# A change to a kernel

A Trainium2 kernel in raw Bass. Each change is traced through the code before it is run; then its result is given, and at the end why.

## The inputs

From the reference program:

~~~python
D_MODEL = 1024
BATCH = 1
SEQ = 512
DEPTH = 1
DEC_BATCH = 1
DEC_SEQ = 256
PAST_LEN = 128
D_MIX = D_MODEL
D_ATT = D_MIX // 2
D_CONV = D_MIX - D_ATT
ATT_HEAD_DIM = 64
N_ATT_HEADS = D_ATT // (2 * ATT_HEAD_DIM)
N_MAPS = 2 * N_ATT_HEADS
V_HEAD_DIM = 2 * ATT_HEAD_DIM
CONV_WIDTH = 3
D_IN = 3 * D_ATT + 3 * D_CONV
Q_BLOCK = 128
NUM_BUCKETS = 32
MAX_DISTANCE = 128
N_GROUPS = 4
EXPERTS_PER_GROUP = 4
N_EXPERTS = N_GROUPS * EXPERTS_PER_GROUP
TOP_K_IN_GROUP = 2
D_EXPERT = 256
PLE_DIM = 256
EPS = 1e-6
kernel_name = "hymba_diffattn_shortconv_hmoe_encoder"
_drawn_inputs = setup_inputs
def setup_inputs(seed: int = 0) -> dict:
    key = jax.random.key(seed)
    ks = jax.random.split(key, 26)
    f32 = jnp.float32
    nrm = lambda k, shape, s: jax.random.normal(k, shape, f32) * s
    gain = lambda k, shape: 1.0 + 0.02 * jax.random.normal(k, shape, f32)
    return {
        "x_prompt": nrm(ks[0], (BATCH, SEQ, D_MODEL), 1.0),
        "x_sample": nrm(ks[1], (DEC_BATCH, DEC_SEQ, D_MODEL), 1.0),
        "p_prompt": nrm(ks[2], (DEPTH, BATCH, SEQ, PLE_DIM), 1.0),
        "p_sample": nrm(ks[3], (DEPTH, DEC_BATCH, DEC_SEQ, PLE_DIM), 1.0),
        "norm_mix": gain(ks[4], (DEPTH, D_MODEL)),
        "w_in": nrm(ks[5], (DEPTH, D_MODEL, D_IN), D_MODEL ** -0.5),
        "q_norm": gain(ks[6], (DEPTH, ATT_HEAD_DIM)),
        "k_norm": gain(ks[7], (DEPTH, ATT_HEAD_DIM)),
        "lambda_q1": nrm(ks[8], (DEPTH, ATT_HEAD_DIM), 0.1),
        "lambda_k1": nrm(ks[9], (DEPTH, ATT_HEAD_DIM), 0.1),
        "lambda_q2": nrm(ks[10], (DEPTH, ATT_HEAD_DIM), 0.1),
        "lambda_k2": nrm(ks[11], (DEPTH, ATT_HEAD_DIM), 0.1),
        "attn_sub_norm": gain(ks[12], (DEPTH, V_HEAD_DIM)),
        "conv_w": nrm(ks[13], (DEPTH, CONV_WIDTH, D_CONV), CONV_WIDTH ** -0.5),
        "w_out": nrm(ks[14], (DEPTH, D_MIX, D_MODEL), D_MIX ** -0.5),
        "rel_bias": nrm(ks[15], (NUM_BUCKETS, N_MAPS), 0.1),
        "norm_ffn": gain(ks[16], (DEPTH, D_MODEL)),
        "w_group": nrm(ks[17], (DEPTH, D_MODEL, N_GROUPS), D_MODEL ** -0.5),
        "b_group": nrm(ks[18], (DEPTH, N_GROUPS), 0.01),
        "w_erouter": nrm(ks[19], (DEPTH, D_MODEL, N_EXPERTS), D_MODEL ** -0.5),
        "b_erouter": nrm(ks[20], (DEPTH, N_EXPERTS), 0.01),
        "w_gate_up": nrm(ks[21], (DEPTH, N_EXPERTS, D_MODEL, 2 * D_EXPERT), D_MODEL ** -0.5),
        "w_down": nrm(ks[22], (DEPTH, N_EXPERTS, D_EXPERT, D_MODEL), D_EXPERT ** -0.5),
        "w_ple_proj": nrm(ks[23], (DEPTH, PLE_DIM, D_MODEL), PLE_DIM ** -0.5),
        "w_ple_gate": nrm(ks[24], (DEPTH, D_MODEL, D_MODEL), D_MODEL ** -0.5),
        "ple_norm": gain(ks[25], (DEPTH, D_MODEL)),
    }
def setup_inputs(seed=0):
    import zlib
    import numpy as np
    out = dict(_drawn_inputs(seed))
    spreads = {}
    factors = {'q_norm': 3.594,
     'k_norm': 2.901,
     'lambda_k1': 8.0,
     'lambda_q2': 8.0,
     'attn_sub_norm': 4.706,
     'norm_ffn': 2.847,
     'b_group': 6.245,
     'b_erouter': 5.25,
     'ple_norm': 7.369}
    for name, (base, spread) in spreads.items():
        noise = np.random.default_rng([zlib.crc32(name.encode()), seed]).standard_normal(out[name].shape)
        drawn = base * np.exp(spread * noise) if base else spread * noise
        out[name] = __import__('jax').numpy.asarray(drawn.astype(out[name].dtype))
    for name, factor in factors.items():
        out[name] = (out[name] * factor).astype(out[name].dtype)
    return out
~~~

## The kernel

This version passes the check below. Parts that the changes do not touch are left out, as marked.

~~~python
from contextlib import ExitStack
import numpy as np
import concourse.bass as bass
from concourse import mybir
F32 = mybir.dt.float32
F32R = mybir.dt.float32r
F16 = mybir.dt.float16
I32 = mybir.dt.int32
U32 = mybir.dt.uint32
ALU = mybir.AluOpType
ACT = mybir.ActivationFunctionType
AX_X = mybir.AxisListType.X
P = 128
D = 1024
KD = D // P
SEQS = (512, 256)
TOK = sum(SEQS)
TILES = TOK // P
# ... lines 19 to 33 left out
N = 512
ROUTES = G + E
PAIRS = 2 * TOK
# ... lines 37 to 40 left out
LEVELS = TOK // P
# ... lines 42 to 49 left out
RS = 6
# ... lines 51 to 85 left out
def build(nc, x, xT, pT, w_in, w_out, w_ple, w_moe, w_gate, w_route, gains, cols, rows, rel_bias,
# ... lines 87 to 90 left out
    h2_dram = nc.dram_tensor("h2_rows", (TOK, D), F32, kind="Internal").ap()
    x2_dram = nc.dram_tensor("x2_rows", (TOK, D), F32, kind="Internal").ap()
    y_dram = nc.dram_tensor("moe_rows", (PAIRS, D), F32, kind="Internal").ap()
    ctx = ExitStack()
    with ctx:
        base = 16512
        sizes = dict(W=WS * 8192, RAW=RS * 4096, A=49152, R1=12288, R2=12288, R3=12288, R4=12288,
# ... lines 98 to 110 left out
        W = sb("w_split", [P, WS, 2, 2, N], F32R, "W")
        RAW = sb("w_raw", [P, RS, 2, N], F32, "RAW")
        hTp = sb("h_T_prompt", [P, 2, KD, SEQS[0]], F32R, "A")
        hTs = sb("h_T_sample", [P, 2, KD, SEQS[1]], F32R, "A", 32768)
        xTr = [sb(f"x_T{j}", [P, 2, TOK], F32, r, o_) for j, (r, o_) in enumerate(
# ... lines 116 to 118 left out
        tok_tmp = [sb(f"tok_tmp{i}", [P, N], F32, "TMP", 2048 * i) for i in range(2)]
        sq_tmp = sb("sq_tmp", [P, N], F32, "TMP", 4096)
        cT = sb("c_T", [P, 4, TOK], F32, "R1")
        uT = sb("u_T", [P, 4, TOK], F32, "R2")
        convT = sb("conv_T", [P, 4, TOK], F32, "R1")
        kT = sb("k_T", [P, HEADS, TOK], F32, "R2")
        v = sb("v_tok", [P, TILES, N], F32, "R1")
# ... lines 126 to 139 left out
        conv_hi = [sb(f"mix_conv_hi{i}", [P, 4, P], F32R, r, o_) for i, (r, o_) in enumerate(
            (("RAW", 16384), ("A", 43008), ("A", 40960), ("A", 43008), ("A", 40960), ("A", 43008)))]
# ... lines 142 to 144 left out
        aT = [sb(f"a_T{i}", [P, N], F32, "A", 21504 + 2048 * i) for i in range(2)]
        o_tok = [sb(f"o_tok{i}", [P, N], F32, "A", 25600 + 2048 * i) for i in range(3)]
        s_sb = [[sb(f"s{i}_{m}", [P, N], F32, "TMP", 4096 * i + 2048 * m) for m in range(2)]
                for i in range(2)]
        xr = sb("x_again", [P, D], F32, "RAW")
        x2Ts = [sb("x2_T", [P, KD, P], F32, "RAW", 4096)] * (TILES - 1) + [
            sb("x2_T_last", [P, KD, P], F32, "RAW", 20480)]
        h2 = [sb(f"h2_{i}", [P, D], F32, "RAW", 16384 + 4096 * i) for i in range(2)]
        h2_last = sb("h2_last", [P, D], F32, "RAW", 4096)
# ... lines 154 to 165 left out
        more = [sb(f"w_raw_more{i}", [P, 2, N], F32, "A", o_)
                for i, o_ in enumerate((8192, 36864, 40960, 45056, 0, 4096))]
        room = [sb(f"w_raw_room{i}", [P, 2, N], F32, "R3", 4096 * i) for i in range(6)]
        first_raw = [sb(f"w_raw_first{j}", [P, 2, N], F32, "A", o_)
# ... lines 170 to 181 left out
        yb = [sb("moe_y0", [P, 2, N], F32, "R1", 4096), sb("moe_y1", [P, 2, N], F32, "X")]
        ga = [sb("pick0_0", [P, D], F32, "A", 40960), sb("pick0_1", [P, D], F32, "A", 0)]
        gb = [sb("pick1_0", [P, D], F32, "A", 45056), sb("pick1_1", [P, D], F32, "A", 4096)]
# ... lines 185 to 259 left out
        bank = [ctx.enter_context(nc.psum_tensor(f"bank{i}", [P, N], F32)) for i in range(8)]
# ... lines 261 to 270 left out
        part_ld = [sem(f"part_loaded{j}") for j in range(4)]
        xrow_ld = [sem(f"x_part_loaded{j}") for j in range(3)]
# ... lines 273 to 301 left out
        late_ld, d_hot, pe_tab, d_tab, g_now = (sem(n) for n in (
# ... lines 303 to 319 left out
        pk_ld = [sem(f"picked{i}") for i in range(2)]
# ... lines 321 to 329 left out
        def tk(i):
            return slice(i * P, (i + 1) * P)
# ... lines 332 to 353 left out
        PIECES = [((2 * (i % 2), 0, N), (2 * (i % 2) + 1, N, D)) for i in range(TILES - 1)] + [
            ((2, 0, N), (3, N, N + N // 2), (1, N + N // 2, D))]
        PICKS = (0, 1, 2, 0, 3, 4, 5)
# ... lines 357 to 401 left out
        def raw(u):
            return RAW[:, u % RS], raw_ld[u % RS], u // RS + 1
# ... lines 404 to 420 left out
        def span(i):
            return ((slice(i, i + 1), slice(0, SEQS[0]), 0) if i < 4 else
                    (slice(2 * i - 8, 2 * i - 6), slice(SEQS[0], TOK), 1))
# ... lines 424 to 427 left out
                else:
                    o_, xh, xl = (out[:, (c % 2) * SEQS[1]:(c % 2 + 1) * SEQS[1]], hTs[:, 0, k],
                                  hTs[:, 1, k])
                once = i < 4 or c % 2 == 0
                done = i < 4 or c % 2 == 1
                nc.tensor.matmul(o_, w[:, 0, k % 2, tk(c)], xh, start=first and once, stop=False)
                nc.tensor.matmul(o_, w[:, 0, k % 2, tk(c)], xl, start=False, stop=False)
                ins = nc.tensor.matmul(o_, w[:, 1, k % 2, tk(c)], xh, start=False, stop=last and done)
            return ins
        def keys(i):
            return (0, SEQS[0]) if i < PROMPT_TILES else (SEQS[0], SEQS[1])
        ITEMS = [(0, 0), (0, 1), (1, 0), (2, 0), (3, 0), (1, 1), (2, 1), (3, 1)] + [
            (h, i) for i in range(2, TILES) for h in range(HEADS)]
        NI = len(ITEMS)
        VP = PROMPT_TILES
        V_AT = {1 + j: j for j in range(4)}
        LATE_UNITS = {w: OUT0 + 4 + j for j, w in enumerate((2, 3, 5, 6))}
        LAST_ITEM = [max(w for w in range(NI) if ITEMS[w][1] == i) for i in range(TILES)]
        O_AT = {LAST_ITEM[i] + 2: i for i in range(TILES)}
        CONV_AT = {**{5: (0, 0), 6: (0, 1)},
                   **{9 + 4 * i + half: (i + 1, half) for i in range(4) for half in range(2)}}
        ATT_AT = {7 + 4 * i + half: (i, half) for i in range(TILES - 1) for half in range(2)}
        STAT_AT = {9 + 4 * i: i for i in range(4)}
        H2_AT = {10 + 4 * i: i for i in range(4)}
        SPLIT_AT = {7 + 4 * i: i + 1 for i in range(5)}
        PLE_BANK = ((5, 6), (1, 2), (5, 6), (1, 2), (5, 6), (3, 5))
        ROUTE_AT = {13 + 4 * i: i for i in range(3)}
        TOP_AT = {14 + 4 * i + part: (i, part) for i in range(3) for part in range(3)}
        FIRST_HI = (0, 1, 3, 2)
        block = ctx.enter_context(nc.Block())
        @block.sync
        def _(sp):
            def unit(src, u):
                dst, loaded, _ = raw(u)
                if u >= RS:
                    sp.wait_ge(lo_done, u - RS + 1)
                sp.dma_start(dst, src).then_inc(loaded, 16)
            def x_row(i):
                if i >= 3:
                    sp.wait_ge(a_xq, i - 2)
                elif i == 2:
                    sp.wait_ge(a_xh, 4)
                sp.dma_start(xrow[i % 3][:], x[tk(i)]).then_inc(xrow_ld[i % 3], 16)
            def toeplitz(h):
                src = bass.AP(bias_rows.tensor, 2 * h * P * REL + P,
                              [[REL - 1, P], [P * REL, 2], [1, GW]])
                sp.dma_start(toep[h][:], src).then_inc(toep_ld[h], 16)
# ... lines 475 to 482 stand in the diff
            for i in range(3):
                x_row(i)
            for u in range(4, PLE0):
                if u == 6:
                    for i in range(3, TILES):
                        x_row(i)
                unit(w_in[u] if u < OUT0 else w_out[u - OUT0], u)
                if u == 8:
                    sp.wait_ge(g_xr, 2)
                    with nc.allow_non_contiguous_dma(reason="one value of a token"):
                        sp.dma_start(scale_dram.rearrange("i p -> p i"), x_rstd[:]).then_inc(sc_st, 16)
                    sp.wait_ge(sc_st, 16)
                    for q in range(2):
                        sp.dma_start(rs[q][:], bass.AP(scale_dram.tensor, q * SEQS[0], [[0, P], [1, SEQS[q]]])
                                     ).then_inc(rs_ld, 16)
                if u == 13:
                    sp.wait_ge(g_sum, 2 + len(RUNS))
                    sp.dma_start(bias_dram, bias_sb[:]).then_inc(b_st, 16)
                if u == 15:
                    sp.wait_ge(b_st, 16)
                    sp.dma_start(bias_rows, bass.AP(bias_dram.tensor, 0, [[REL, MAPS], [0, P], [1, REL]])
                                 ).then_inc(b_st, 16)
                if u == 20:
                    sp.dma_start(cl[:], late).then_inc(late_ld, 16)
                    for j in range(2):
                        sp.dma_start(y_dram[j * TOK:j * TOK + P], zeros).then_inc(late_ld, 16)
                    sp.wait_ge(b_st, 32)
                    sp.wait_ge(a_xq, TILES)
                    toeplitz(0)
            sp.wait_ge(pe_acc, TILES * V_B + VP)
            for h in range(1, HEADS):
                toeplitz(h)
            sp.wait_ge(pe_acc, 36)
            sp.dma_start(gain2[:], gains[1]).then_inc(gain2_ld, 16)
            def x_again(i):
                if i == 0:
                    sp.wait_ge(lo_done, PLE0 - 1)
                else:
                    sp.wait_ge(d_x2, 2 * i)
                sp.dma_start(xr[:], x[tk(i)]).then_inc(xr_ld, 16)
            def store_h2(i):
                if i < TILES - 1:
                    sp.wait_ge(d_h2, 2 * i + 2)
                    sp.dma_start(h2_dram[tk(i)], h2[i % 2][:]).then_inc(h_st[i % 2], 16)
                    return
                for half in range(2):
                    c = slice(half * N, (half + 1) * N)
# ... lines 530 to 563 left out
            for j in range(4, 6):
                sp.wait_ge(lo_done, MOE0 + j - RS + 1)
                sp.dma_start(RAW[:, (MOE0 + j) % RS], w_moe[E - 1, j]).then_inc(lp_ld[j], 16)
# ... lines 567 to 575 left out
            moe_unit((3, 3))
            sp.wait_ge(d_route, 1)
            def expert(k):
                ex = sp.value_load(etab[0:1, bass.ds(k, 1)], min_val=0, max_val=E - 1)
                return w_moe[bass.ds(ex, 1)].rearrange("a j p k n -> (a j) p k n")
            def set_unit(src, j):
                sp.dma_start(RAW[:, (MOE0 + j) % RS], src[j]).then_inc(lp_ld[j], 16)
            n = sp.value_load(trips[0:1, 0:1], min_val=1, max_val=OVER_TILES + 1)
            src = expert(0)
            for j in range(4):
                set_unit(src, j)
            for j in range(4, 6):
                sp.wait_ge(lp_lo, j - 3)
                moe_unit((2, j))
            for j in (2, 0):
                sp.wait_ge(lp_lo, {0: 4, 2: 3}[j])
                moe_unit((3, j))
            with sp.Fori(0, n) as i:
                src = expert(i + 1)
                for j in range(4):
                    sp.wait_ge(lp_lo, i * 4 + (j + 5))
                    set_unit(src, j)
                src = expert(i)
                for j in range(4, 6):
                    sp.wait_ge(lp_y, i * 2 + (j - 3))
                    set_unit(src, j)
            for j in range(2):
                moe_unit((5, j))
            sp.wait_ge(pe_gu, 1)
            for j in range(4, 6):
                moe_unit((3, j))
            for j in range(2, 4):
                moe_unit((5, j))
            for j in range(4, 6):
                sp.wait_ge(pe_y, j - 3)
                moe_unit((4, j))
            for u in STREAM:
                if (u[0] > 5 or u in ((5, 4), (5, 5))) and u[0] <= LAST:
                    moe_unit(u)
            for g in range(4):
                moe_unit((LAST + 1, g))
            def x2_again(i):
                sp.wait_ge(lo_done, MOE0 + AT[(LAST - 1 if i < 4 else LAST), i] + 1)
                sp.dma_start(x2[i][:], x2_dram[tk(i)]).then_inc(room_ld[i], 16)
            def pick(q):
                i, b = PICKS[q], (q + 1) % 2
# ... lines 622 to 627 stand in the diff
            sp.wait_ge(y_st[0], 16 * 6)
            sp.wait_ge(y_st[1], 16 * 7)
            sp.wait_ge(lp_done, 1)
            sp.wait_ge(lo_done, MOE0 + AT[LAST - 1, 5] + 1)
            for j in range(2):
                pick_first(j)
            for g in range(4, FIN_UNITS):
                moe_unit((LAST + 1, g))
# ... lines 636 to 642 stand in the diff
            sp.wait_ge(d_hot, TILES)
            sp.dma_start(gain[:], gains[2]).then_inc(gain_ld, 16)
            x2_again(3)
            sp.wait_ge(d_x3, 4)
            pick(3)
            for i in range(TILES):
                if i + 4 < len(PICKS):
                    sp.wait_ge(d_x3, 2 * (i + 3))
                    pick(i + 4)
                if i == 0:
                    for j in range(4, TILES):
                        x2_again(j)
                dst = y_prompt[tk(i)] if i < PROMPT_TILES else y_sample[tk(i - PROMPT_TILES)]
                for q, (_, c0, c1) in enumerate(PIECES[i]):
                    sp.wait_ge(d_out, 2 * i + q + 1)
                    sp.dma_start(dst[:, c0:c1], outb[:, c0:c1]).then_inc(o_st[c0 // N], 16)
            sp.wait_ge(o_st[0], 16 * TILES)
            sp.wait_ge(o_st[1], 16 * (TILES + 1))
        @block.gpsimd
        def _(pool):
            pool.memset(mhalf[:], -0.5).then_inc(g_sum, 1)
            pool.wait_ge(g_sum, 1)
            steps = [1]
            def inv_root(ss, n, e):
                steps[0] += 1
                pool.tensor_scalar(ss, ss, e, None, ALU.add).then_inc(g_sum, 1)
                pool.wait_ge(g_sum, steps[0])
                return pool.tensor_tensor(ss, ss, mhalf[:, 0:n], ALU.pow)
            pool.wait_ge(a_xq, TILES)
            pool.tensor_scalar(x_veps[:], x_rstd[:], EPS, EPS, ALU.add, ALU.mult).then_inc(g_xr, 1)
            inv_root(x_rstd[:], TILES, EPS).then_inc(g_xr, 1)
            pool.wait_ge(c_ld, 16 * 6)
            for k, c0, c1 in RUNS:
                pool.tensor_scalar(bias_sb[:, c0:c1], relb[:, k:k + 1].broadcast_to([MAPS, c1 - c0]),
                                   -1.0, None, ALU.mult).then_inc(g_sum, 1)
            steps[0] += len(RUNS)
            def o_std(i):
                ss = o_ssq[:, HEADS * i:HEADS * (i + 1)]
                pool.wait_ge(a_o, 2 * (LAST_ITEM[i] + 1))
                inv_root(ss, HEADS, VD * EPS).then_inc(g_os, 1)
            def x2_std(i):
                ss = x2_ssq[:, i:i + 1]
                pool.wait_ge(a_x2, i + 1)
                inv_root(ss, 1, EPS).then_inc(g_x2, 1)
            for w in range(NI + 1):
                if w in O_AT:
                    o_std(O_AT[w])
# ... lines 690 to 693 left out
            pool.wait_ge(pe_o, NI)
            pool.memset(xg[0][:], 0.0).then_inc(gch, 1)
            pool.wait_ge(d_p, 1)
            pool.memset(x_first[:], 0.0).then_inc(gch, 1)
            steps[0] += 2
            pool.wait_ge(a_x2, TILES)
            pool.tensor_scalar(x2_part[:], x2_part[:], EPS, None, ALU.add).then_inc(g_sum, 1)
            pool.wait_ge(g_sum, steps[0] - 1)
            pool.wait_ge(a_x2, TILES + 1)
            last = x2_ssq[:, TILES - 1:TILES]
            pool.tensor_tensor(last, last, x2_part[:], ALU.add).then_inc(g_sum, 1)
            pool.wait_ge(g_sum, steps[0])
            pool.tensor_tensor(last, last, mhalf[:, 0:1], ALU.pow).then_inc(g_x2, 1)
            def fetch(buf, rows_, loaded):
                pool.indirect_dma_start(buf[:], None, h2_dram,
                                        bass.IndirectOffsetOnAxis(ap=rows_, axis=0),
                                        bounds_check=TOK - 1, oob_is_err=False).then_inc(loaded, 16)
            def put(buf, rows_, stored):
                pool.indirect_dma_start(y_dram, bass.IndirectOffsetOnAxis(ap=rows_, axis=0),
                                        buf[:].rearrange("p a n -> p (a n)"), None,
                                        bounds_check=PAIRS - 1, oob_is_err=False).then_inc(stored, 16)
            def gather_x(t):
                if t > 2:
                    pool.wait_ge(pe_xt, 2 * (t - 2))
                fetch(x_first if t == 1 else xg[1 + t % 2], src_u[:, t:t + 1], xg_ld[t % 2])
            pool.wait_ge(gch, 2)
            pool.wait_ge(h_st[0], 16 * TILES // 2)
            pool.wait_ge(h_st[1], 16 * (TILES // 2 + 1))
            pool.wait_ge(d_tab, 1)
            fetch(xg[0], src_u[:, LOOP_TILE + 1:LOOP_TILE + 2], lp_xg)
            gather_x(1)
            pool.wait_ge(d_tab, 2)
            pool.tensor_copy(now_d[:], dst_u[:, LOOP_TILE + 1:LOOP_TILE + 2]).then_inc(g_now, 1)
            pool.wait_ge(pe_ple, 2 * TILES - 1)
            for i in range(2):
                pool.memset(xg[1 + i][:], 0.0).then_inc(gch, 1)
            def column(k):
                return pool.value_load(ctab[0:1, bass.ds(k, 1)], min_val=0, max_val=COLS - 1)
            pool.wait_ge(d_tab, 4)
            pool.wait_ge(d_route, 1)
            pool.sem_inc(lp_free, 1)
            pool.tensor_copy(now_u[:], src_u[:, bass.ds(column(0), 1)]).then_inc(g_now, 1)
            pool.wait_ge(g_now, 2)
            pool.wait_ge(lp_xt, 2)
            pool.sem_inc(g_go, 1)
            fetch(xg[0], now_u[:], lp_xg)
            for i in range(2):
# ... lines 741 to 747 stand in the diff
                put(yb[0], now_d[:], lp_st)
                pool.wait_ge(lp_st, i * 16 + 16)
                pool.sem_inc(lp_free, 1)
                pool.tensor_copy(now_d[:], dst_u[:, bass.ds(column(i), 1)]).then_inc(g_now, 1)
                pool.tensor_copy(now_u[:], src_u[:, bass.ds(column(i + 1), 1)]).then_inc(g_now, 1)
                pool.wait_ge(g_now, i * 2 + 4)
                pool.wait_ge(lp_xg, i * 16 + 32)
                pool.wait_ge(lp_xt, i * 2 + 4)
                pool.sem_inc(g_go, 1)
                fetch(xg[0], now_u[:], lp_xg)
            pool.sem_inc(lp_done, 1)
            for t in range(1, LAST + 1):
                if t + 3 <= LAST:
                    gather_x(t + 3)
                pool.wait_ge(a_y, 2 * t)
                if t == LAST - 1:
                    for j in range(2):
                        pool.wait_ge(part_ld[j], 32)
                put(yb[t % 2], dst_u[:, t:t + 1], y_st[t % 2])
            pool.wait_ge(lp_xg, n * 16 + 32)
            pool.sem_inc(g_go, 1)
            pool.wait_ge(a_ple, 3 * TILES - 1)
            inv_root(e_ssq[:], TILES, EPS).then_inc(g_es, 1)
        @block.scalar
        def _(act):
            act.dma_start(colv[:, 0:15 + 2 * KD], cols).then_inc(gain_ld, 16)
            def x_hi(k):
                if k == 1:
                    act.wait_ge(xrow_ld[2], 16)
                elif k % 2 == 0:
                    act.wait_ge(part_ld[k // 2], 16)
                act.activation(hTp[:, 0, k], xTr[k // 2][:, k % 2, 0:SEQS[0]], ACT.Copy,
                               scale=colv[:, 23 + k:24 + k]).then_inc(a_xh, 1)
            def x_hi_sample(k):
                if k == 0:
                    act.wait_ge(gain2_ld, 16)
# ... lines 784 to 790 stand in the diff
                act.activation(tabs[:, c:c + 1], eps[:], func)
            act.wait_ge(dch, 1)
            table(ACT.Sqrt, 0)
            act.wait_ge(gain_ld, 16)
# ... lines 795 to 801 stand in the diff
                for k in (2 * j, 2 * j + 1):
                    x_hi(k)
                    x_hi_sample(k)
                split_hi(j)
            act.dma_start(cst[:], consts).then_inc(c_ld, 16)
            act.dma_start(halves16[:], counts).then_inc(c_ld, 16)
            act.dma_start(lamv[:], rows[:, 0:4 * HD]).then_inc(c_ld, 16)
            act.dma_start(bias_row[:], rows[:, 4 * HD:4 * HD + ROUTES]).then_inc(c_ld, 16)
            act.dma_start(relb[:], rel_bias).then_inc(c_ld, 16)
            act.dma_start(wr[:], w_route).then_inc(c_ld, 16)
            for i in range(3):
                x_square(i)
            split_hi(4)
            split_hi(5)
            for i in range(3, TILES):
                x_square(i)
            split_hi(6)
            split_hi(7)
            def exps(w):
                nk = keys(ITEMS[w][1])[1]
                for m in range(2):
                    act.wait_ge(d_s, 2 * w + m + 1)
                    s = s_sb[w % 2][m][:, 0:nk]
                    act.activation(s, s, ACT.Exp, bias=mn[:, 2 * w + m:2 * w + m + 1], scale=-1.0,
                                   accum_out=Z[:, 2 * w + m:2 * w + m + 1]).then_inc(a_e, 1)
            def next_unit(b, i):
                u = 4 * (b + 1) + i
                if b > CONV_B and i < 4:
                    slot_free(act, u)
                    split_hi(u)
            def v_out(i):
                n = TILES * V_B + i
                act.wait_ge(pe_acc, n + 1)
                act.activation(v[:, i], bank[n % 3][:], ACT.Copy,
                               scale=x_rstd[:, i:i + 1]).then_inc(acc_free[n % 3], 1)
            for b in range(6):
                for i in range(TILES if b < V_B else VP):
                    n = TILES * b + i
                    if b == CONV_B:
                        act.wait_ge(pe_acc, n + 1)
                        cs, ts, sample = span(i)
                        act.activation(cT[:, cs, ts], bank[n][:].rearrange("p (c t) -> p c t", c=1 + sample),
                                       ACT.Copy).then_inc(acc_free[n % 3], 1)
                    elif b == X_B and i == 1:
                        act.wait_ge(rs_ld, 32)
                        for q in range(2):
                            act.activation(rs2[q][:], rs[q][:], ACT.Square).then_inc(a_b, 1)
# ... lines 849 to 947 left out
            def last_stats(half):
                c = slice(half * N, (half + 1) * N)
# ... lines 950 to 970 left out
            for half in range(2):
                c = slice(half * N, (half + 1) * N)
# ... lines 973 to 975 left out
            def ple_out(i, halves=(0, 1)):
                for half in halves:
                    act.wait_ge(pe_ple, 2 * i + half + 1)
                    act.activation(ple[i][:, half * N:(half + 1) * N], bank[PLE_BANK[i][half]][:],
# ... lines 980 to 1017 left out
            def loop_hi(i, j):
                act.wait_ge(lp_ld[j], i * 16 + 16)
                act.activation(W[:, WSLOT[1, j], 0], RAW[:, (MOE0 + j) % RS], ACT.Copy).then_inc(lp_hi, 1)
# ... lines 1021 to 1029 left out
            with act.Fori(0, n) as i:
# ... lines 1031 to 1039 left out
                act.activation(ple[5][:, N:D], bank[PLE_BANK[5][1]][:], ACT.Copy).then_inc(lp_aat, 1)
# ... lines 1041 to 1111 left out
            for i in range(TILES):
                if i + 1 < TILES:
                    x3T_hi(i + 1)
                for q, (b, c0, c1) in enumerate(PIECES[i]):
                    act.wait_ge(pe_g, 2 * i + q + 1)
                    if i >= 1:
                        act.wait_ge(d_out, 2 * (i - 1) + c0 // N + 1)
                    act.activation(sig[:, c0:c1], bank[b][:, 0:c1 - c0], ACT.Sigmoid).then_inc(a_g2, 1)
        @block.vector
        def _(dve):
# ... lines 1122 to 1128 left out
            def x_lo(k):
                dve.wait_ge(a_xh, 2 * k + 1)
                dve.scalar_tensor_tensor(out=hTp[:, 1, k], in0=xTr[k // 2][:, k % 2, 0:SEQS[0]],
                                         scalar=colv[:, 23 + k:24 + k], in1=f(hTp[:, 0, k]),
                                         op0=ALU.mult, op1=ALU.subtract).then_inc(d_xl, 1)
            def x_lo_sample(k):
                dve.wait_ge(a_xh, 2 * k + 2)
                dve.scalar_tensor_tensor(out=hTs[:, 1, k], in0=xTr[k // 2][:, k % 2, SEQS[0]:TOK],
# ... lines 1137 to 1139 left out
            dve.tensor_copy(W[:, 0, 0, 0], RAW[:, 0, 0]).then_inc(d_xl, 1)
# ... lines 1141 to 1143 left out
            dve.tensor_tensor(W[:, 0, 1, 0], RAW[:, 0, 0], f(W[:, 0, 0, 0]),
# ... lines 1145 to 1148 left out
            dve.tensor_tensor(W[:, 0, 1, 1], RAW[:, 0, 1], f(W[:, 0, 0, 1]),
# ... lines 1150 to 1299 left out
            def x2_sum(i, half):
                c = slice(half * N, (half + 1) * N)
# ... lines 1302 to 1304 left out
            def h2_norm(i):
# ... lines 1306 to 1308 left out
                for half in range(2):
                    c = slice(half * N, (half + 1) * N)
# ... lines 1311 to 1375 left out
            def top(i, part):
                lem = r_lem[:, 0]
                if part == 0:
                    best_group(i, lem)
                elif part == 1:
                    best(r_O[:, 0, i], lem, r_m1[:, i:i + 1])
                    link(dve.scalar_tensor_tensor(out=lem, in0=r_O[:, 0, i], scalar=-1.0e30,
                                                  in1=lem, op0=ALU.mult, op1=ALU.add))
                else:
                    best(r_O[:, 1, i], lem, r_m2[:, i:i + 1])
                    dve.tensor_tensor(r_M[:, i], r_O[:, 0, i], r_O[:, 1, i], ALU.add).then_inc(d_m, 1)
                    dve.wait_ge(d_m, i + 1)
                    link(dve.tensor_tensor(r_C[:, i + 1], r_C[:, i], r_M[:, i], ALU.add))
            def top_of_two():
                i = TILES - 2
                two = slice(i, TILES)
                best_of_two(r_O[:, 0, two], r_lem[:], r_m1[:, two])
                link(dve.scalar_tensor_tensor(out=r_lem[:], in0=r_O[:, 0, two], scalar=-1.0e30,
                                              in1=r_lem[:], op0=ALU.mult, op1=ALU.add))
                best_of_two(r_O[:, 1, two], r_lem[:], r_m2[:, two])
                dve.tensor_tensor(r_M[:, two], r_O[:, 0, two], r_O[:, 1, two], ALU.add).then_inc(d_m, 1)
                dve.wait_ge(d_m, TILES - 1)
                dve.tensor_tensor(r_C[:, i + 1], r_C[:, i], r_M[:, i], ALU.add).then_inc(d_m, 1)
            scores(1)
            link(dve.memset(r_C[:, 0], 0.0))
            link(dve.memset(slots[:], float(SKIP)))
            for w in range(1, NI + 1):
                if w == NI - 1:
                    scores(w)
                    combine(w)
                if w - 1 in O_AT:
                    mix_lo(O_AT[w - 1])
                if w in ROUTE_AT:
                    logits(ROUTE_AT[w])
                if 2 <= w < NI - 1:
                    scores(w)
                if w in LATE_UNITS:
                    split_lo(LATE_UNITS[w])
                if w - 1 in ATT_AT:
                    x2_sum(*ATT_AT[w - 1])
                if w in O_AT:
                    o_norm(O_AT[w])
                if w in H2_AT:
                    h2_norm(H2_AT[w])
                if w == 4:
                    split_conv_lo(0)
                if w in SPLIT_AT:
# ... lines 1423 to 1429 stand in the diff
                if w < NI - 1:
                    combine(w)
            logits(TILES - 3)
            x2_sum(TILES - 2, 1)
            o_norm(TILES - 1)
            for part in range(3):
                top(TILES - 3, part)
            mix_lo(TILES - 1)
            tile_hots(TILES - 4)
            split_lo(PLE0)
            h2_norm(TILES - 2)
            split_lo(PLE0 + 1)
            x2_sum(TILES - 1, 0)
            dve.wait_ge(a_p, 1)
            dve.tensor_tensor(p_T[:, :, 1], p_raw[:], f(p_T[:, :, 0]), ALU.subtract).then_inc(d_p, 1)
            def last_gain(half):
                c = slice(half * N, (half + 1) * N)
                dve.wait_ge(d_x2, 2 * (TILES - 1) + half + 1)
                dve.wait_ge(pe_r, TILES - 1)
                dve.tensor_tensor(h2_last[:, c], x2[TILES - 1][:, c], gain2[:, c],
                                  ALU.mult).then_inc(d_h2, 1)
            x2_sum(TILES - 1, 1)
            last_gain(0)
            logits(TILES - 2, 0)
            best_group(TILES - 2, r_lem[:, 0])
            last_gain(1)
            logits(TILES - 1)
            best_group(TILES - 1, r_lem[:, 1])
            top_of_two()
            q3 = [2, 3, E]
            late3 = slice(TILES - 3, TILES)
            tok3 = cl[:, L_TOK:L_N].rearrange("p (j i) -> p j i", j=2)[:, :, late3]
            link(dve.tensor_tensor(p_hot[:].rearrange("p (j i) e -> p j i e", j=2), r_O[:, :, late3],
                                   bc(tok3.unsqueeze(3), q3), ALU.mult))
            link(dve.memset(val_f[:, 0:1], float(SKIP)))
            dve.wait_ge(pe_rk, 1)
            rank = bank[7][:, 0:3 * E].rearrange("p (i e) -> p i e", i=3)
            link(dve.tensor_tensor(p_t[:].rearrange("p (j i) e -> p j i e", j=2), r_O[:, :, late3],
                                   bc(rank.unsqueeze(1), q3), ALU.mult))
            link(dve.reduce_sum(p_rk[:], p_t[:], AX_X))
            dve.tensor_tensor(p_hots[:], bc(cl[:, L_IOTA:L_IOTA + P].unsqueeze(1), [6, P]),
                              bc(p_rk[:].unsqueeze(2), [6, P]), ALU.is_equal).then_inc(d_hot, 1)
            dve.tensor_tensor(r_ge[:], r_lg[:, :, 0:G], bc(r_gm[:].unsqueeze(2), [TILES, G]),
                              ALU.subtract).then_inc(d_lg, 1)
            dve.tensor_tensor(r_e2[:], r_m2[:], r_m1[:], ALU.subtract).then_inc(d_lg, 1)
            no, nl = SETS, LEVELS + 1
            link(dve.tensor_tensor(p_ge[:], bc(p_rk[:].unsqueeze(2), [6, nl]),
# ... lines 1477 to 1479 left out
            main, over = slice(1, E + 1), slice(E + 1, COLS)
            link(dve.tensor_tensor(val_f[:, main], slots[:, 0:E], bank[4][:, 0:E], ALU.add))
            main = slice(0, E + 1)
            link(dve.tensor_scalar(sec_f[:, main], val_f[:, main], float(TOK), -float(TOK),
# ... lines 1484 to 1541 left out
            def loop_lo(k, j):
                dve.wait_ge(lp_hi, k)
                dve.tensor_tensor(W[:, WSLOT[1, j], 1], RAW[:, (MOE0 + j) % RS], f(W[:, WSLOT[1, j], 0]),
# ... lines 1545 to 1552 left out
            link(dve.tensor_scalar(sec_f[:, over], val_f[:, over], float(TOK), -float(TOK),
# ... lines 1554 to 1580 left out
                link(dve.reduce_sum(r_gs[:], r_ge[:], AX_X))
                link(dve.scalar_tensor_tensor(out=wgt[:, 0:TILES], in0=r_e2[:], scalar=1.0, in1=r_gs[:],
                                              op0=ALU.add, op1=ALU.mult))
                link(dve.reciprocal(wgt[:, 0:TILES], wgt[:, 0:TILES]))
                link(dve.tensor_tensor(wgt[:, TILES:2 * TILES], wgt[:, 0:TILES], r_e2[:], ALU.mult))
                link(dve.tensor_scalar(late_w[:], r_O[:, 0, 0, LATE:LATE + 2], wgt[:, 0:1], None, ALU.mult))
                link(dve.scalar_tensor_tensor(out=late_w[:], in0=r_O[:, 1, 0, LATE:LATE + 2],
                                              scalar=wgt[:, TILES:TILES + 1], in1=late_w[:],
                                              op0=ALU.mult, op1=ALU.add))
                for e in range(2):
                    ins = dve.tensor_scalar(late_hot[:, e * P:(e + 1) * P], cl[:, L_IOTA:L_IOTA + P],
                                            late_rank[:, e:e + 1], late_w[:, e:e + 1],
                                            ALU.is_equal, ALU.mult)
                ins.then_inc(d_hot, 1)
            for t in range(2, LAST + 1):
                if t == LAST:
                    late_hots()
                if t > 2:
                    if t < LAST:
                        moe_lo((t + 1, 2))
                    actT_lo(t - 1)
                if t < LAST:
                    moe_lo((t + 1, 3))
                moe_lo((t, 4))
                act_mul(t)
                if t < LAST:
                    xT_lo(t + 1)
                else:
                    actT_lo(LAST)
                moe_lo((t, 5))
                if t + 2 <= LAST:
                    moe_lo((t + 2, 0))
                    moe_lo((t + 2, 1))
            def x3_first():
                dve.wait_ge(room_ld[0], 16 * 6)
                dve.wait_ge(part_ld[0], 32)
                for half in range(2):
                    h_ = slice(half * N, (half + 1) * N)
                    link(dve.scalar_tensor_tensor(out=ga[1][:, h_], in0=ga[1][:, h_], scalar=wgt[:, 0:1],
                                                  in1=x2[0][:, h_], op0=ALU.mult, op1=ALU.add))
                dve.wait_ge(part_ld[1], 32)
                for half in range(2):
                    h_ = slice(half * N, (half + 1) * N)
                    dve.scalar_tensor_tensor(out=ga[1][:, h_], in0=gb[1][:, h_],
                                             scalar=wgt[:, TILES:TILES + 1], in1=ga[1][:, h_],
                                             op0=ALU.mult, op1=ALU.add).then_inc(d_x3, 1)
# ... lines 1627 to 1634 stand in the diff
                        ins = dve.scalar_tensor_tensor(out=x2[i][:, h_], in0=buf[b][:, h_],
                                                       scalar=wgt[:, c:c + 1], in1=x2[i][:, h_],
                                                       op0=ALU.mult, op1=ALU.add)
                        if j == 0:
                            link(ins)
                        else:
                            ins.then_inc(d_x3, 1)
            def x3T_lo(i, halves=(0, 1)):
                for half in halves:
                    dve.wait_ge(a_x3, 2 * i + half + 1)
                    dve.tensor_tensor(x3T[i % 2][1][:, 4 * half:4 * half + 4],
                                      bank[6 + half][:].rearrange("p (k t) -> p k t", k=4),
                                      f(x3T[i % 2][0][:, 4 * half:4 * half + 4]),
                                      ALU.subtract).then_inc(d_x3t, 1)
            def ple_gain(i):
                dve.wait_ge(a_ple, 2 * TILES + i)
                link(dve.tensor_tensor(ple[i][:], ple[i][:], gain[:], ALU.mult))
            x3_first()
            for g in range(2):
                moe_lo((LAST + 1, g))
            x3T_lo(0, (0,))
            moe_lo((LAST + 1, 2))
            x3T_lo(0, (1,))
            moe_lo((LAST + 1, 3))
            for g in range(4, FIN_UNITS):
                moe_lo((LAST + 1, g))
            x3(1)
            x3T_lo(1)
            x3(2)
            dve.wait_ge(gain_ld, 32)
            for i in range(TILES):
                ple_gain(i)
                if i == 0:
                    x3T_lo(2)
                    x3(3)
                    x3(4)
                    dve.wait_ge(g_es, 1)
                for q, (_, c0, c1) in enumerate(PIECES[i]):
                    c = slice(c0, c1)
                    dve.wait_ge(a_g2, 2 * i + q + 1)
                    if i >= 1:
                        dve.wait_ge(o_st[c0 // N], 16 * i)
                    link(dve.scalar_tensor_tensor(out=outb[:, c], in0=sig[:, c],
                                                  scalar=e_ssq[:, i:i + 1], in1=ple[i][:, c],
                                                  op0=ALU.mult, op1=ALU.mult))
                    dve.tensor_tensor(outb[:, c], outb[:, c], x2[i][:, c],
                                      ALU.add).then_inc(d_out, 1)
                if 0 < i < TILES - 2:
                    x3T_lo(i + 2)
                if 0 < i < len(PICKS) - 4:
                    x3(i + 4)
        @block.tensor
        def _(pe):
# ... lines 1688 to 1696 left out
            def scores(w):
# ... lines 1698 to 1701 left out
                for c in range(0, nk, 256):
                    for m in range(2):
                        r = slice(m * HD, (m + 1) * HD)
# ... lines 1705 to 1918 left out
            late3 = slice(TILES - 3, TILES)
# ... lines 1920 to 1971 left out
            def raw_down(half, a, done):
                w = RAW[:, (MOE0 + 4 + half) % RS]
# ... lines 1974 to 2042 left out
            def turn_first(half):
# ... lines 2044 to 2047 left out
                for q in range(4):
                    k = slice((4 * half + q) * P, (4 * half + q + 1) * P)
                    pe.matmul(out[:, tk(q)], ga[1][:, k], ident, start=(q == 0), stop=False)
# ... lines 2051 to 2056 left out
            def gate(i, q):
                b, c0, c1 = PIECES[i][q]
                half, c = c0 // N, slice(c0 % N, c0 % N + c1 - c0)
# ... lines 2060 to 2083 left out
def units(w):
    k, n = w.shape
    return np.ascontiguousarray(
        w.reshape(k // 256, 2, P, n // N, N).transpose(3, 0, 2, 1, 4).reshape(-1, P, 2, N))
def kernel(**inputs):
# ... lines 2089 to 2093 left out
    w_in = a["w_in"][0]
    order = [4, 5, 3, 0, 1, 2]
    w_in = np.concatenate([w_in[:, N * b:N * (b + 1)] for b in order], axis=1)
    gu = a["w_gate_up"][0].reshape(E, 4, 2, P, N).transpose(0, 1, 3, 2, 4)
    dn = a["w_down"][0].reshape(E, 2, P, 2, N).transpose(0, 3, 2, 1, 4)
    conv = a["conv_w"][0].reshape(3, 4, P).transpose(2, 0, 1).reshape(P, 12)
    cst, late = constants()
    data = {
        "x": x,
        "xT": x.T.reshape(4, 2, P, TOK).transpose(0, 2, 1, 3),
        "pT": np.roll(p.T.reshape(2, P, TILES, P).transpose(1, 2, 0, 3), 1, axis=1),
        "w_in": units(w_in),
# ... lines 2106 to 2139 left out
~~~

## The check

Each version is built for the chip and then run in the instruction-level simulator with its race detector on. The run must end, and the outputs must be finite and agree with the reference within bounds. A version can fail by a data race, a semaphore race, a deadlock, NaN or inf, wrong values, a read of memory that it has not written, or a refusal by the build. The simulator fills memory that was never written with NaN and refuses most reads of bytes that still belong to an earlier tile.

## Change 1, to the kernel above

~~~diff
--- before.py
+++ after.py
@@ -475,8 +475,8 @@
             sp.dma_start(xTr[0][:, 0, 0:SEQS[0]], xT[0, :, 0, 0:SEQS[0]]).then_inc(part_ld[0], 16)
             sp.dma_start(RAW[:, 0, 0], w_in[0][:, 0]).then_inc(raw_ld[0], 16)
             sp.dma_start(xTr[0][:, 0, SEQS[0]:TOK], xT[0, :, 0, SEQS[0]:TOK]).then_inc(gain2_ld, 16)
-            sp.dma_start(RAW[:, 0, 1], w_in[0][:, 1]).then_inc(xrow_ld[1], 16)
             sp.dma_start(xTr[0][:, 1], xT[0, :, 1]).then_inc(xrow_ld[2], 16)
+            sp.dma_start(RAW[:, 0, 1], w_in[0][:, 1]).then_inc(late_ld, 16)
             for j in range(1, 4):
                 sp.dma_start(xTr[j][:], xT[j]).then_inc(part_ld[j], 16)
                 unit(w_in[j], j)
@@ -622,6 +622,13 @@
                 for j, buf in ((0, ga), (1, gb)):
                     sp.dma_start(buf[b][:], y_dram[j * TOK + i * P:j * TOK + (i + 1) * P]
                                  ).then_inc(pk_ld[b], 16)
+            def pick_halves(q):
+                i, b = PICKS[q], (q + 1) % 2
+                for half in range(2):
+                    c = slice(half * N, (half + 1) * N)
+                    for j, buf in ((0, ga), (1, gb)):
+                        sp.dma_start(buf[b][:, c], y_dram[j * TOK + i * P:j * TOK + (i + 1) * P, c]
+                                     ).then_inc(part_ld[2 + half], 16)
             def pick_first(j):
                 sp.dma_start((ga, gb)[j][1][:], y_dram[j * TOK:j * TOK + P]).then_inc(part_ld[j], 16)
             x2_again(0)
@@ -636,7 +643,7 @@
             x2_again(1)
             sp.wait_ge(y_st[0], 16 * 7)
             sp.wait_ge(y_st[1], 16 * 8)
-            pick(1)
+            pick_halves(1)
             x2_again(2)
             sp.wait_ge(pe_x3, 2)
             pick(2)
@@ -741,7 +748,7 @@
                 pool.wait_ge(gch, 3 + i)
                 gather_x(2 + i)
             n = pool.value_load(trips[0:1, 0:1], min_val=1, max_val=OVER_TILES + 1)
-            pool.wait_ge(late_ld, 48)
+            pool.wait_ge(late_ld, 64)
             with pool.Fori(0, n) as i:
                 pool.wait_ge(lp_ay, i * 2 + 2)
                 pool.sem_inc(g_go, 1)
@@ -784,7 +791,7 @@
                 act.activation(hTs[:, 0, k], xTr[k // 2][:, k % 2, SEQS[0]:TOK], ACT.Copy,
                                scale=colv[:, 23 + k:24 + k]).then_inc(a_xh, 1)
             def x_square(i):
-                act.wait_ge(xrow_ld[i % 3], 16 * (i // 3 + 1 + (i % 3 > 0)))
+                act.wait_ge(xrow_ld[i % 3], 16 * (i // 3 + 1 + (i % 3 > 1)))
                 act.activation(xrow[i % 3][:], xrow[i % 3][:], ACT.Square, scale=D ** -0.5,
                                accum_out=x_rstd[:, i:i + 1]).then_inc(a_xq, 1)
             def table(func, c):
@@ -795,7 +802,7 @@
             x_hi(0)
             x_hi_sample(0)
             x_hi(1)
-            act.wait_ge(xrow_ld[1], 16)
+            act.wait_ge(late_ld, 16)
             act.activation(W[:, 0, 0, 1], RAW[:, 0, 1], ACT.Copy).then_inc(hi_done, 1)
             x_hi_sample(1)
             for j in range(1, 4):
@@ -1423,7 +1430,7 @@
                     split_conv_lo(SPLIT_AT[w])
                 if w in ROUTE_AT and ROUTE_AT[w]:
                     if ROUTE_AT[w] == 1:
-                        dve.wait_ge(late_ld, 48)
+                        dve.wait_ge(late_ld, 64)
                     tile_hots(ROUTE_AT[w] - 1)
                 if w in TOP_AT:
                     top(*TOP_AT[w])
@@ -1627,8 +1634,11 @@
             def x3(q):
                 i, b = PICKS[q], (q + 1) % 2
                 dve.wait_ge(room_ld[i], 16 * 6)
-                dve.wait_ge(pk_ld[b], 32 * ((q + 1) // 2))
+                if q > 1:
+                    dve.wait_ge(pk_ld[b], 32 * (q // 2))
                 for half in range(2):
+                    if q == 1:
+                        dve.wait_ge(part_ld[2 + half], 48)
                     h_ = slice(half * N, (half + 1) * N)
                     for j, buf in ((0, ga), (1, gb)):
                         c = j * TILES + i
~~~

### Trace

1. Hunks in order.
   - Sync prologue: `RAW[:, 0, 1]` moves one place later, and its increment goes from `xrow_ld[1]` to `late_ld`. `xTr[0][:, 1]` is issued one place earlier, still on `xrow_ld[2]`.
   - New `pick_halves(q)`: four half-width loads into `ga[b]` and `gb[b]`, on `part_ld[2]` and `part_ld[3]`.
   - `pick(1)` becomes `pick_halves(1)`.
   - Pool: the `late_ld` wait goes from 48 to 64.
   - `x_square`: the extra 16 now applies only for `i % 3 > 1`.
   - Scalar: `wait_ge(xrow_ld[1], 16)` becomes `wait_ge(late_ld, 16)`.
   - Vector: the `late_ld` wait goes from 48 to 64.
   - `x3(q)`: the `pk_ld` wait is 32 * (q // 2) and is skipped for q = 1; `part_ld[2 + half]` at 48 is waited for inside the half loop when q = 1.

2. Total of `late_ld`. The increments are 16 from `RAW[:, 0, 1]`, 16 from `sp.dma_start(cl[:], late)` and 2 * 16 from the two `zeros` stores at u == 20, giving 64. Both raised waits name 64, the full total, so neither can pass with a part of `cl` or of the zero rows outstanding. Waits on `late_ld` inside left-out lines cannot be seen.

3. Can the scalar engine's `wait_ge(late_ld, 16)` be met by the later loads? The u == 20 loads come after `unit(..., 20)`, which runs `sp.wait_ge(lo_done, 15)`. The low split of unit 0 uses `f(W[:, 0, 0, 1])`, and that array is written by the scalar activation placed after this very wait. The vector engine's own wait line lies among lines 1145 to 1148, unseen, but its operand is the scalar engine's output. So the u == 20 increments lie behind the scalar wait, and 16 can come only from the one load. The Trainium skill's DMA page says only a full 16 means that the data has landed when one load is in flight, which is this case.

4. `RAW[:, 0, 1]` after the move. The scalar reader is `act.activation(W[:, 0, 0, 1], RAW[:, 0, 1], ...)` behind the new wait. The vector reader `dve.tensor_tensor(W[:, 0, 1, 1], RAW[:, 0, 1], f(W[:, 0, 0, 1])` needs the scalar result, and follows it by its own wait, unseen among lines 1145 to 1148. The refill of slot 0 is unit 6, behind `lo_done` 1. Write, reads and refill form a chain.

5. `xTr[0][:, 1]` goes out earlier, with its semaphore unchanged. `x_hi(1)` waits `xrow_ld[2]` at 16. The next increment of that semaphore is `x_row(2)`, behind `a_xh` 4, which is `x_hi(0)`, `x_hi_sample(0)`, `x_hi(1)`, `x_hi_sample(1)`. The scalar waits themselves, in order, are `xrow_ld[2]` then `late_ld`; the loads are issued without a wait on the scalar engine, so no cycle arises.

6. Counts of `xrow_ld` against `x_square`.
   - Semaphore 0: rows 0 and 3 give 16 and 32; waits are 16 * (0+1+0) = 16 and 32.
   - Semaphore 1: now rows 1 and 4 only, 16 and 32; waits for i = 1 and i = 4 are 16 and 32.
   - Semaphore 2: `xTr[0][:, 1]`, row 2, row 5 give 16, 32, 48; waits for i = 2 and i = 5 are 32 and 48.
   
   Row 4 is issued behind `a_xq` 2, so after `x_square(1)` has passed its wait; its increments cannot fill the count of row 1. Row 1 is no longer mixed with the weight load either.

7. Where do the half loads put their data? For q = 1, i = 1 and b = 0. Half 0 covers columns 0:512 of `ga[0]` and `gb[0]` on `part_ld[2]`; half 1 covers 512:1024 on `part_ld[3]`. DRAM rows are 128 to 255 and 768+128 to 768+255, the same rows as `pick(1)` read, with matching shapes [128, 512] and a contiguous last dimension of 2048 bytes. All operands are SBUF and DRAM, legal for a sync-engine load. `c` is local to the helper, and `N` is 512.

8. Count of `part_ld[2]` and `part_ld[3]`. Each has 16 from `sp.dma_start(xTr[j][:], xT[j])`, then 2 * 16, so 48, which is what `dve.wait_ge(part_ld[2 + half], 48)` names. The two loads sharing the semaphore may finish in any order, yet 48 is the whole sum. The early wait `act.wait_ge(part_ld[k // 2], 16)` for k = 4 and 6 could only be disturbed by loads issued after the expert phase, long after the scalar engine passed it. The pool waits on `part_ld[j]` at 32 use j = 0, 1 only, and the prologue `xT` loads and `pick_first` feed those with 16 + 16, untouched.

9. Count of `pk_ld`. `pick_first` never used it.
   - `pk_ld[0]` now has q = 3, 5: totals 32, 64. Waits 32 * (3 // 2) = 32 and 32 * (5 // 2) = 64.
   - `pk_ld[1]` has q = 2, 4, 6: totals 32, 64, 96. Waits 32, 64, 96.
   
   The old factor (q + 1) // 2 would have asked 64 for q = 3; the new one does not, so no hang there.

10. Could a later pick fill an earlier wait? `d_x3` is 2 after `x3_first`, then 4, 6, 8, 10, 12, 14. `pick(3)` waits 4; `pick(4)` waits 6, after `x3(2)`; `pick(5)` waits 8, after `x3(3)`; `pick(6)` waits 10, after `x3(4)`. Each pick is issued only once the preceding user of its slot and semaphore has passed.

11. Overwrites of `ga[0]` and `gb[0]`. The half loads stand exactly where `pick(1)` stood, behind `y_st[0]` 112, `y_st[1]` 128 and the earlier `lo_done` and `lp_done` waits. They touch the same bytes and no others, so the last users of A 40960 to 49151 are as well separated as before. The next writer, `pick(3)`, waits `d_x3` 4. That value needs both halves of `x3(1)`, each behind its own `part_ld`; all four loads have landed before the slot is rewritten.

12. Vector order inside `x3(1)`. Half 0 reads `ga[0]` then `gb[0]` in columns 0:512 after `part_ld[2]` reaches 48; half 1 waits `part_ld[3]` before its columns. The `link(ins)` after j = 0 and the `d_x3` increment after j = 1 are unchanged. Does any engine wait form a loop? The sync engine issues all four loads without waiting on `x3(1)`, then `x2_again(2)` and `pe_x3` 2, which belongs to tile 0. The vector engine needs only loads already issued, so the wait ends.

13. Weighing: every printed count matches its increments, and no path leads to an overwrite or a stuck wait. The riskiest new access is the vector read of `ga[0]`/`gb[0]` by halves, closed by `dve.wait_ge(part_ld[2 + half], 48)`; next is `late_ld` at 16, closed by the `lo_done` 15 wait before the u == 20 loads. What remains is a possible unseen use of `late_ld`, `xrow_ld[1]` or `pk_ld` in left-out lines. The forecast is that the version passes.

Verdict before the run: it passes the check (chance of passing: 88 in 100).

### Result

The version passed the check.

## Why change 1 passed

A near version failed with a semaphore race:

~~~text
SemaphoreRace: Activation (I-1141) waits for semaphore $129 x_part_loaded1 >= 16, which can be met by SP (I-268) (incremented it to 16) and also by SP (I-276) (incremented it to 32): on hardware the wait may pass after either.
~~~

From that version to this one:

~~~diff
--- before.py
+++ after.py
@@ -477,5 +477,5 @@
             sp.dma_start(xTr[0][:, 0, SEQS[0]:TOK], xT[0, :, 0, SEQS[0]:TOK]).then_inc(gain2_ld, 16)
             sp.dma_start(xTr[0][:, 1], xT[0, :, 1]).then_inc(xrow_ld[2], 16)
-            sp.dma_start(RAW[:, 0, 1], w_in[0][:, 1]).then_inc(xrow_ld[1], 16)
+            sp.dma_start(RAW[:, 0, 1], w_in[0][:, 1]).then_inc(late_ld, 16)
             for j in range(1, 4):
                 sp.dma_start(xTr[j][:], xT[j]).then_inc(part_ld[j], 16)
@@ -749,5 +749,5 @@
                 gather_x(2 + i)
             n = pool.value_load(trips[0:1, 0:1], min_val=1, max_val=OVER_TILES + 1)
-            pool.wait_ge(late_ld, 48)
+            pool.wait_ge(late_ld, 64)
             with pool.Fori(0, n) as i:
                 pool.wait_ge(lp_ay, i * 2 + 2)
@@ -792,5 +792,5 @@
                                scale=colv[:, 23 + k:24 + k]).then_inc(a_xh, 1)
             def x_square(i):
-                act.wait_ge(xrow_ld[i % 3], 16 * (i // 3 + 1 + (i % 3 > 0)))
+                act.wait_ge(xrow_ld[i % 3], 16 * (i // 3 + 1 + (i % 3 > 1)))
                 act.activation(xrow[i % 3][:], xrow[i % 3][:], ACT.Square, scale=D ** -0.5,
                                accum_out=x_rstd[:, i:i + 1]).then_inc(a_xq, 1)
@@ -803,5 +803,5 @@
             x_hi_sample(0)
             x_hi(1)
-            act.wait_ge(xrow_ld[1], 16)
+            act.wait_ge(late_ld, 16)
             act.activation(W[:, 0, 0, 1], RAW[:, 0, 1], ACT.Copy).then_inc(hi_done, 1)
             x_hi_sample(1)
@@ -1431,5 +1431,5 @@
                 if w in ROUTE_AT and ROUTE_AT[w]:
                     if ROUTE_AT[w] == 1:
-                        dve.wait_ge(late_ld, 48)
+                        dve.wait_ge(late_ld, 64)
                     tile_hots(ROUTE_AT[w] - 1)
                 if w in TOP_AT:
~~~

The weakest place is the scalar wait that guards the read of `RAW[:, 0, 1]`. In the near version that load and `x_row(1)` both add 16 to `xrow_ld[1]`. `x_row(1)` has no wait of its own, and the scalar engine waits for 16. The message names exactly this: the wait can be met by SP (I-268) or SP (I-276).

Here the load uses `late_ld`. Its next increments, at `u == 20`, come behind `x_row(2)` and its `sp.wait_ge(a_xh, 4)`. The fourth `a_xh` increment is `x_hi_sample(1)`, which stands after `act.wait_ge(late_ld, 16)`, so only one load can meet that wait. The raised waits name the total, 16 + 16 + 32 = 64, and `x_square(1)` now needs 16.

The deciding caution, about a wait on a semaphore that two DMAs in flight share, comes from the Trainium skill's DMA page; the message shows the checker's form.

The kernel before the change shared `xrow_ld[1]` too. There `xTr[0][:, 1]` was issued after the RAW load, and `x_hi(1)` waited for it first. Both span 128 partitions, hence 16 engines, and by the skill's strongly ordered increment that wait already implied the RAW data. Likely the checker reasons similarly. The near version reversed the two loads and lost this.

On a chip. No chip run of this version is shown, and a pass in the simulator leaves that open.

The trace in hindsight. Step 3 decided it, by asking whether later loads could meet the `late_ld` wait at 16. Its route through `lo_done` 15 leaned on a left-out vector wait; the printed `a_xh` 4 wait, counted in step 5 for another semaphore, closes it without that. Step 6 saw the removed mixing but did not say why sharing becomes unsafe once the loads swap. Recounted, 64 for `late_ld`, 48 for `part_ld[2]` and `part_ld[3]`, and 32, 64 and 32, 64, 96 for `pk_ld` hold. Step 11 on earlier users of the slot and step 12 on `pe_x3` rested partly on unseen lines. The pass settles, for the simulator, the doubt about unseen waits on the changed semaphores.

To carry over. When two loads on one queue are reordered, check whether a wait on the later one was covering a semaphore that the earlier one shares with another load; if so, give that load a semaphore whose next increment is ordered after the wait or after the increments that the wait counts, and recount every wait on both.
